# A change to a kernel

A Trainium2 kernel in Tile. Each change is traced through the code before it is run; then its result is given, and at the end why.

## The inputs

From the reference program:

~~~python
D_MODEL = 1024
BATCH = 1
SEQ = 1024
DEPTH = 1
SSD_EXPAND = 2
D_INNER = SSD_EXPAND * D_MODEL
SSD_HEAD_DIM = 64
SSD_HEADS = D_INNER // SSD_HEAD_DIM
SSD_GROUPS = 4
SSD_HEADS_PER_GROUP = SSD_HEADS // SSD_GROUPS
SSD_STATE = 128
SSD_CONV = 4
SSD_CHUNK = 128
SSD_CONV_DIM = D_INNER + 2 * SSD_GROUPS * SSD_STATE
MLA_HEADS = 16
MLA_Q_LORA = 256
MLA_KV_LORA = 128
MLA_NOPE = 64
MLA_ROPE = 32
MLA_QK_DIM = MLA_NOPE + MLA_ROPE
MLA_V_DIM = 64
MLA_WIDTH = MLA_HEADS * MLA_V_DIM
ROPE_THETA = 10000.0
ATTN_Q_BLOCK = 128
D_FF = 2816
FFN_CONV = 3
NORM_EPS = 1e-6
OFF_Z = D_INNER
OFF_XBC = OFF_Z + SSD_CONV_DIM
OFF_DT = OFF_XBC + SSD_HEADS
OFF_QA = OFF_DT + MLA_Q_LORA
OFF_KVA = OFF_QA + MLA_KV_LORA
OFF_KR = OFF_KVA + MLA_ROPE
IN_COLS = OFF_KR + 2 * D_MODEL
kernel_name = "hybrid_ssd_mla_gated_convffn"
~~~

The reference program's inputs, by name, type and shape:

~~~text
x: float32 [1, 1024, 1024]
norm_mix_g: float32 [1, 1024]
w_in: float32 [1, 1024, 7616]
conv_ssd_w: float32 [1, 4, 3072]
conv_ssd_b: float32 [1, 3072]
dt_bias: float32 [1, 32]
a_log: float32 [1, 32]
d_skip: float32 [1, 32]
ssd_norm_g: float32 [1, 2048]
w_ssd_proj: float32 [1, 2048, 1024]
q_a_norm_g: float32 [1, 256]
w_uq: float32 [1, 256, 1536]
kv_a_norm_g: float32 [1, 128]
w_ukv: float32 [1, 128, 2048]
q_norm_g: float32 [1, 96]
k_norm_g: float32 [1, 96]
w_mla_proj: float32 [1, 1024, 1024]
gate_b: float32 [1, 2048]
w_o: float32 [1, 1024, 1024]
norm_ffn_g: float32 [1, 1024]
w_up: float32 [1, 1024, 5632]
conv_ffn_w: float32 [1, 3, 5632]
conv_ffn_b: float32 [1, 5632]
w_down: float32 [1, 2816, 1024]
~~~

## The kernel

This version passes the check below. Parts that the changes do not touch are left out, as marked.

~~~python
from contextlib import ExitStack
import numpy as np
import concourse.bass as bass
import concourse.tile as tile
from concourse import mybir
from concourse._compat import with_exitstack
F32 = mybir.dt.float32
F32R = mybir.dt.float32r
I32 = mybir.dt.int32
AF = mybir.ActivationFunctionType
ALU = mybir.AluOpType
AX = mybir.AxisListType
PSUM = bass.MemoryType.PSUM
P = 128
T = 1024
NT = T // P
D = 1024
KD = D // P
# ... lines 19 to 21 left out
GROUPS = 4
MH = 16
FFT = 22
# ... lines 25 to 28 left out
CG_GATEB = CG_CONVB + 24
CG_SSDG = CG_GATEB + 16
CG_DSKIP = CG_SSDG + 16
# ... lines 32 to 42 left out
NCOL = CG_KR + 32
# ... lines 44 to 47 left out
PACE = (
# ... lines 49 to 60 left out
def tile_hybrid_layer(ctx: ExitStack, tc: tile.TileContext, x, cols, cons, w_main, w_small, w_uq, w_ukv,
                      w_ssd, w_mla, w_o, w_up, w_down, out, pace=PACE):
    nc = tc.nc
    V, S, G, PE = nc.vector, nc.scalar, nc.gpsimd, nc.tensor
    const = ctx.enter_context(tc.tile_pool(name="const", bufs=1))
    dram = ctx.enter_context(tc.tile_pool(name="dram", bufs=1, space=bass.MemoryType.DRAM))
    wpool = ctx.enter_context(tc.tile_pool(name="wpool", bufs=2))
    lt = ctx.enter_context(tc.tile_pool(name="lt", bufs=3))
    hp = ctx.enter_context(tc.tile_pool(name="hp", bufs=16))
    pl = ctx.enter_context(tc.tile_pool(name="pl", bufs=2, space=PSUM))
# ... lines 71 to 78 stand in the diff
    x2_d = dram.tile([T, D], F32, name="x2_d")
    cl = const.tile([P, NCOL], F32, name="cl")
    cn = const.tile([P, NCON], F32, name="cn")
    ident = cn[:, CC_ID:CC_ID + 128]
    tri = cn[:, CC_TRI:CC_TRI + 128]
    ones = cn[:, CC_ONE:CC_ONE + 128]
    hgb = const.tile([P, 16], F32, name="hgb")
    hds = const.tile([P, 16], F32, name="hds")
    qg = const.tile([P, 1], F32, name="qg")
# ... lines 88 to 91 left out
    def col(c):
        return cl[:, c:c + 1]
    def hs_(half):
        return slice(half * 512, half * 512 + 512)
    def rsqrt_mean(dst, ss, n):
# ... lines 97 to 100 left out
        V.tensor_scalar(dst.bitcast(I32), v.bitcast(I32), 1, None, op0=ALU.logical_shift_right)
        V.tensor_scalar(dst.bitcast(I32), dst.bitcast(I32), -1.0, float(0x5F3759DF), op0=ALU.mult, op1=ALU.add)
        for _ in range(3):
# ... lines 104 to 114 left out
    def raw_load(src, k, s, raw):
        nc.sync.dma_start(out=raw, in_=src[k * P:(k + 1) * P, s])
        return raw
    def ordered_split(raw):
        t = act_tile()
        a, v = last(mybir.EngineType.Activation), last(mybir.EngineType.DVE)
        S.copy(t[:, 0, :], raw)
        behind(a)
        V.tensor_sub(t[:, 1, :], raw, t[:, 0, :].bitcast(F32))
        behind(v)
        return t
    def split(raw, hi, lo, eng=None):
        S.copy(hi, raw)
        (eng or V).tensor_sub(lo, raw, hi.bitcast(F32))
    w_eng = [G]
    def load_split(src, n, hi, lo):
        raw = wpool.tile([P, 512], F32, name="wraw", bufs=2)[:, 0:n]
        nc.sync.dma_start(out=raw, in_=src)
        split(raw, hi, lo, w_eng[0])
    def load_w(src, shape):
        hi = wpool.tile(shape, F32R, name="whi")
        lo = wpool.tile(shape, F32R, name="wlo")
        n = shape[1] // 2
        for j in range(2):
            s = slice(j * n, (j + 1) * n)
            flat = "p a b -> p (a b)"
            load_split(src[:, s, :].rearrange(flat), 512, hi[:, s, :].rearrange(flat), lo[:, s, :].rearrange(flat))
        return hi, lo
    def mm3(ps, a, b, first, last, **more):
        (ah, al), (bh, bl) = a, b
        PE.matmul(ps, lhsT=ah, rhs=bh, start=first, stop=False, **more)
# ... lines 146 to 173 stand in the diff
    def act_tile():
        return hp.tile([P, 2, 512], F32R, name="h")
    def load_act(src, r0, s):
        raw = lt.tile([P, 512], F32, name="lt")
        nc.sync.dma_start(out=raw, in_=src[r0:r0 + P, s])
        t = act_tile()
        split(raw, t[:, 0, :], t[:, 1, :])
        return t
    def steps(ws, acts, ps, ks, n):
        for k in ks:
            hi, lo = ws[k // KD]
            mm3(ps, (hi[:, k % KD, :], lo[:, k % KD, :]), (acts[k][:, 0, :], acts[k][:, 1, :]), k == 0, k == n - 1)
            yield True
    def lin_tile():
        return pl.tile([P, 512], F32, name="lin")
    def drain(gens):
        for g in gens:
            for _ in g:
# ... lines 192 to 194 left out
    def advance(n):
        while n > 0 and background:
            r = next(background[0], None)
            if r is None:
                background.pop(0)
            elif not r:
# ... lines 201 to 207 left out
    def flush(left=0):
        while len(background) > left:
            for _ in background[0]:
                assert _
            background.pop(0)
    def norm(tiles, outs, pool, ss=None, junk=None, group=1, alternate=None):
        for i0 in range(0, 4, group):
            st = pool.tile([P, 4, group], F32, name="nst")
            for i in range(group):
                if ss is not None:
                    V.tensor_reduce(st[:, 0, i:i + 1], ss[:, i0 + i, :], axis=AX.X, op=ALU.add)
                elif i % 2:
# ... lines 220 to 223 left out
                yield
            v, r, a = st[:, 1, :], st[:, 2, :], st[:, 3, :]
            V.tensor_scalar(v, st[:, 0, :], 1.0 / D, EPS, op0=ALU.mult, op1=ALU.add)
            V.tensor_scalar(r.bitcast(I32), v.bitcast(I32), 1, None, op0=ALU.logical_shift_right)
            V.tensor_scalar(r.bitcast(I32), r.bitcast(I32), -1.0, float(0x5F3759DF), op0=ALU.mult, op1=ALU.add)
            yield
            for _ in range(3):
# ... lines 231 to 233 left out
                yield
# ... lines 235 to 261 left out
    def gate_tile(ct):
        w = gate0[0] if ct == 0 else load_w(w_main[40 + ct], [P, KD, P])
        for half in range(2):
# ... lines 265 to 268 left out
            gt = lt.tile([P, 512], F32, name="lt")
# ... lines 270 to 276 left out
    staged = []
# ... lines 278 to 281 left out
    def z_tiles(*cts):
        ws = [load_w(w_main[ct], [P, KD, P]) for ct in cts]
        i = 0
        for half in range(2):
# ... lines 286 to 298 left out
                zt = lt.tile([P, 512], F32, name="lt")
# ... lines 300 to 307 left out
    bp = bctx.enter_context(tc.tile_pool(name="bp", bufs=1))
    bps = bctx.enter_context(tc.tile_pool(name="bps", bufs=2, space=PSUM))
    with tc.tile_pool(name="ap", bufs=2) as apool, tc.tile_pool(name="bls", bufs=4, space=PSUM) as bls:
# ... lines 311 to 314 left out
        ws = [(bp.tile([P, 2, 448], F32R, name="shi", bufs=4), bp.tile([P, 2, 448], F32R, name="slo", bufs=4))
# ... lines 316 to 318 left out
        nc.sync.dma_start(out=cl[:, 0:CG_CONVW], in_=cols[:, 0:CG_CONVW])
        nc.sync.dma_start(out=cn, in_=cons[:, 0:NCON])
        raws = []
        def small_load(k):
            raws.append(apool.tile([P, 448], F32, name="wsraw", bufs=3) if k % 5 > 1 else
                        wpool.tile([P, 512], F32, name="wraw", bufs=2)[:, 0:448])
            nc.sync.dma_start(out=raws[k], in_=w_small[:, k, :])
# ... lines 326 to 329 left out
        nc.sync.dma_start(out=cl[:, CG_CONVW:NCOL], in_=cols[:, CG_CONVW:NCOL])
        def small_split(k):
            hi, lo = ws[k // 2]
            S.copy(hi[:, k % 2, :], raws[k])
            G.tensor_sub(lo[:, k % 2, :], raws[k], hi[:, k % 2, :].bitcast(F32))
            if k + 5 < KD:
                small_load(k + 5)
        ss = bp.tile([P, 2, NT], F32, name="lss")
        def small(half, k, banks):
            hi, lo = ws[k // 2]
            for i in range(4):
                tk = slice(i * P, (i + 1) * P)
                mm3(banks[i][:, :448], (h[half][k][:, 0, tk], h[half][k][:, 1, tk]), (hi[:, k % 2, :], lo[:, k % 2, :]),
                    k == 0, k == KD - 1)
        for _ in range(WARM):
            PE.transpose(bps.tile([P, 512], F32, name="tps")[:, 0:P], ident, ident)
        n0, n1 = [norm(xs[i:i + 4], xs[i:i + 4], apool, junk=sq, group=4) for i in (0, 4)]
        for _ in range(4):
# ... lines 348 to 350 left out
        for half in range(2):
            tiles = xs[4 * half:4 * half + 4]
            banks = [bls.tile([P, 512], F32, name="bl") for _ in range(4)]
            for k in range(KD):
                if half:
                    fill()
                h[half].append(transposed(tiles, k, CG_MIX, bps))
                if not half:
                    for _ in range(1 if 1 < k < 6 else 2):
                        next(n1)
                    if k + 1 < KD:
                        small_split(k + 1)
                    else:
                        gate0.append(load_w(w_main[40], [P, KD, P]))
# ... lines 365 to 370 left out
            small(half, KD - 1, banks)
            if not half:
                drain([n1])
                fill()
            for i in range(4):
                t = 4 * half + i
                S.copy(sm[:, t, :], banks[i][:, :448])
                junk = bp.tile([P, 384], F32, name="ljunk", bufs=1)
                S.activation(junk[:, 0:256], sm[:, t, 32:288], AF.Square, accum_out=ss[:, 0, t:t + 1])
                S.activation(junk[:, 256:384], sm[:, t, 288:416], AF.Square, accum_out=ss[:, 1, t:t + 1])
            if not half:
# ... lines 382 to 389 stand in the diff
    rsqrt_mean(rr[:, 1, :], ss[:, 1, :], 128)
    for half in range(2):
        ts_ = slice(4 * half, 4 * half + 4)
        V.tensor_tensor(sm[:, ts_, 32:288], sm[:, ts_, 32:288],
                        rr[:, 0, ts_].unsqueeze(2).broadcast_to([P, 4, 256]), op=ALU.mult)
        V.tensor_tensor(sm[:, ts_, 288:416], sm[:, ts_, 288:416],
                        rr[:, 1, ts_].unsqueeze(2).broadcast_to([P, 4, 128]), op=ALU.mult)
    for half in range(2):
        for b in range(3):
# ... lines 399 to 402 left out
            s = hs_(half)
# ... lines 404 to 406 left out
            V.scalar_tensor_tensor(dl, ps, g, dh.bitcast(F32), op0=ALU.mult, op1=ALU.subtract)
# ... lines 408 to 413 left out
    for tab, c0 in ((rq, CG_QR), (rk, CG_KR)):
        g1 = cl[:, c0:c0 + 16].unsqueeze(1).broadcast_to([P, NT, 16])
        g2 = cl[:, c0 + 16:c0 + 32].unsqueeze(1).broadcast_to([P, NT, 16])
        G.tensor_tensor(tab[:, 0], cos, g1, op=ALU.mult)
        G.tensor_tensor(tab[:, 1], sin, g2, op=ALU.mult)
        G.tensor_tensor(tab[:, 2], sin, g1, op=ALU.mult)
        G.tensor_tensor(tab[:, 3], cos, g2, op=ALU.mult)
    kr = sm[:, :, 416:448]
    sq = bq.tile([P, NT, 32], F32, name="krsq")
    V.tensor_tensor(sq, kr, kr, op=ALU.mult)
    V.tensor_reduce(krs, sq, axis=AX.X, op=ALU.add)
    tmp = bq.tile([P, NT, 16], F32, name="krtmp")
    G.tensor_tensor(krr[:, :, 0:16], kr[:, :, 0:16], rk[:, 0], op=ALU.mult)
    G.tensor_tensor(tmp, kr[:, :, 16:32], rk[:, 1], op=ALU.mult)
    G.tensor_tensor(krr[:, :, 0:16], krr[:, :, 0:16], tmp, op=ALU.subtract)
    G.tensor_tensor(krr[:, :, 16:32], kr[:, :, 0:16], rk[:, 2], op=ALU.mult)
    G.tensor_tensor(tmp, kr[:, :, 16:32], rk[:, 3], op=ALU.mult)
    G.tensor_tensor(krr[:, :, 16:32], krr[:, :, 16:32], tmp, op=ALU.add)
# ... lines 432 to 434 left out
    V.tensor_tensor(v, sm[:, :, 0:32], cl[:, CG_DTB:CG_DTB + 32].unsqueeze(1).broadcast_to([P, NT, 32]),
                    op=ALU.add)
    V.tensor_scalar(e, v, -1.0, None, op0=ALU.mult)
    V.tensor_tensor(e, e, v, op=ALU.min)
    S.activation(e, e, AF.Exp)
    V.tensor_scalar(u, e, 2.0, None, op0=ALU.add)
    V.reciprocal(u, u)
    V.tensor_tensor(e, e, u, op=ALU.mult)
    V.tensor_tensor(u, e, e, op=ALU.mult)
# ... lines 444 to 446 left out
    V.scalar_tensor_tensor(dtt, dtt, 1.0, e, op0=ALU.add, op1=ALU.mult)
    V.tensor_scalar(v, v, 0.0, None, op0=ALU.max)
    V.scalar_tensor_tensor(dtt, dtt, 2.0, v, op0=ALU.mult, op1=ALU.add)
    ea = bq.tile([P, HEADS], F32, name="ea")
    S.activation(ea, cl[:, CG_ALOG:CG_ALOG + 32], AF.Exp)
# ... lines 452 to 464 left out
    V.tensor_scalar(dtt, dtt, 0.5, None, op0=ALU.mult)
# ... lines 466 to 468 left out
    for half in range(2):
# ... lines 470 to 476 left out
    with tc.tile_pool(name="cp", bufs=2) as cp, tc.tile_pool(name="pss", bufs=4, space=PSUM) as pss, \
            tc.tile_pool(name="psv", bufs=2, space=PSUM) as psv:
# ... lines 479 to 489 left out
        def qkv_steps(pr):
            lo = cp.tile([P, 640], F32R, name="wql", bufs=1)
# ... lines 492 to 559 left out
        def maxima(pr, half, hd):
# ... lines 561 to 576 left out
            mc = mcol[hd][:, 0:P:32]
# ... lines 578 to 587 left out
        def key_block(pr, half, j, hd, accs):
# ... lines 589 to 599 left out
            if j == 0:
                accs.append(cp.tile([P, 512], F32, name="acc"))
# ... lines 602 to 610 left out
        def output(pr, half, accs, pv):
# ... lines 612 to 620 left out
            r0 = 4 * (2 * pr + half)
# ... lines 622 to 637 left out
        def attention():
# ... lines 639 to 652 left out
            units = 0
# ... lines 654 to 691 left out
    with tc.tile_pool(name="dp", bufs=2) as dp, tc.tile_pool(name="psx", bufs=1, space=PSUM) as psx, \
            tc.tile_pool(name="psy", bufs=1, space=PSUM) as psy:
# ... lines 694 to 697 left out
        for raw in craws:
# ... lines 699 to 776 left out
        def ssd_state(g, c, inp, st):
            hs = slice(8 * g, 8 * g + 8)
            _, _, _, xde, bt = inp
# ... lines 780 to 789 left out
        def ssd_output(g, c, inp, st):
            abc, seg, xdt, _, _ = inp
# ... lines 792 to 804 left out
            if (g, c) != (GROUPS - 2, NT - 1):
# ... lines 806 to 809 left out
            V.scalar_tensor_tensor(x[:, :, cs], zts.pop(0), 0.5, x[:, :, cs], op0=ALU.mult, op1=ALU.mult)
        sums = {}
        squared = [None]
        def ssd_squares(g, c):
            if c % 4 == 0:
                sums[g, c // 4] = dp.tile([P, 512], F32, name="sqs")
            sq = dp.tile([P, 4, P], F32, name="sq_", bufs=1)
            S.activation(sq, chan[g][:, :, c * P:(c + 1) * P], AF.Square)
            G.tensor_tensor(sq[:, 0:2, :], sq[:, 0:2, :], sq[:, 2:4, :], op=ALU.add)
            G.tensor_tensor(sums[g, c // 4][:, (c % 4) * P:(c % 4 + 1) * P], sq[:, 0, :], sq[:, 1, :], op=ALU.add)
            squared[0] = behind(None)
        def ssd_steps(g):
            st = None
            nxt = ssd_inputs(g, 0)
            yield
            for c in range(NT):
                inp = nxt
                nst = None
                if c < NT - 1:
# ... lines 829 to 831 left out
                    yield
                    nxt = ssd_inputs(g, c + 1)
                    yield
# ... lines 835 to 838 left out
                yield
        def ssd_finish(g, half):
            x, s = chan[g], hs_(half)
            if half:
                ssd_squares(g, NT - 1)
                yield
            np_ = psy.tile([P, 512], F32, name="np_")
            for i in range(4):
                PE.matmul(np_[:, i:i + 1], lhsT=sums[g, half][:, i * P:(i + 1) * P], rhs=ones[:, 0:1],
                          start=True, stop=True)
            rr = dp.tile([P, 4], F32, name="grr")
            rsqrt_mean(rr, np_[:, 0:4], 512)
            yield
            yield
            np_ = psy.tile([P, 512], F32, name="np_")
            for i in range(4):
                PE.transpose(np_[:, i * P:(i + 1) * P], rr[:, i:i + 1].broadcast_to([P, P]), ident)
            for j in range(4):
# ... lines 857 to 884 stand in the diff
        def normalize(n):
            if stores:
                nc.sync.dma_start(out=stores[0][0], in_=stores[0][1])
                stores.pop()
            if loaded:
                raw, rb, dst = loaded.pop()
                G.tensor_tensor(raw, raw, rb, op=ALU.mult)
                behind(squared[0])
                stores.append((dst, raw))
            if n < 16:
                k, s = n // 2, hs_(n % 2)
# ... lines 896 to 898 left out
                for hd in range(2):
                    r0 = 4 * (2 * k + n % 2) + 2 * hd
                    nc.sync.dma_start(out=rb[64 * hd:64 * hd + 64, :],
                                      in_=l_d[r0:r0 + 2, :].rearrange("a b -> (a b)").partition_broadcast(64))
                loaded.append((raw, rb, at_d[k * P:(k + 1) * P, s]))
        def mla_tiles():
            at1 = []
            count = [0]
            def at1_step(j):
                if j % 4 == 2 and 6 <= j < 38:
                    at1.append(ordered_split(staged.pop(0)))
                if j % 4 == 0 and j < 32:
                    staged.append(raw_load(at_d, j // 4, hs_(1), lt.tile([P, 512], F32, name="lt")))
            def y_step(j):
                if 8 <= j < 16 and j % 2 == 0:
                    ya0[j // 2 - 4] = ordered_split(staged.pop(0))
                if 25 <= j:
                    ya0[j - 21] = ordered_split(staged.pop(0))
                if j < 24 and j % 2 == 0:
                    k = j // 2
# ... lines 919 to 925 stand in the diff
                gt = dp.tile([P, 512], F32, name="rb", bufs=3) if n % 5 < 3 else \
                    dp.tile([P, T], F32, name="chan", bufs=4)[:, 0:512]
                ps = lin_tile()
                for k, _ in enumerate(steps([w], (at, at1)[half], ps, range(KD), KD)):
                    if k == 2:
                        nc.gpsimd.dma_start(out=gt, in_=g_d[(8 + ct) * P:(9 + ct) * P, s])
                    if side:
                        side(count[0])
                    count[0] += 1
                    yield True
                V.scalar_tensor_tensor(gt, gt, 1.0, ps, op0=ALU.add, op1=ALU.mult)
                nc.sync.dma_start(out=m_d[ct * P:(ct + 1) * P, s], in_=gt)
            for ct in range(4):
                w = load_w(w_mla[ct], [P, KD, P])
# ... lines 940 to 942 left out
                    behind(name)
                yield from one(w, ct, 0, at1_step)
            for ct in range(4, 8):
                w = load_w(w_mla[ct], [P, KD, P])
                for half in range(2):
                    yield from one(w, ct, half, at1_step)
            count[0] = 0
            for ct in range(4):
# ... lines 951 to 957 stand in the diff
                for kk in range(KD):
                    while ya0[quarter_k(kk, 0)] is None:
                        yield False
                    quarter_step(ps, ws[i], ya0[quarter_k(kk, 0)], kk, True)
                    yield True
        abc_load(0)
        ls = dp.tile([P, P], F32, name="bt")
        lv = l_d.rearrange("r (c t) -> (r c) t", t=P)
        for n, _ in enumerate(conv_group(0)):
# ... lines 967 to 975 left out
        background.append(z_tiles(11))
        fins = []
        for g in range(GROUPS):
            if g + 1 < GROUPS:
# ... lines 980 to 984 left out
            for u, _ in enumerate(ssd_steps(g)):
                advance((u + 1) * n // 23 - u * n // 23)
                if (u % 2 or u == 0) and fins and next(fins[0], 0) == 0:
                    fins.pop(0)
                if u % 3 == 1 and (g < 2 or g == 2 and u < 5):
                    normalize(8 * g + u // 3)
                if u == 14:
                    fins.append(ssd_finish(g, 0))
            fins.append(ssd_finish(g, 1))
            if g + 1 < GROUPS:
                flush(1 if g < 2 else 0)
                later()
                if g == GROUPS - 2:
                    z_load((g + 1) * NT)
        w_eng[0] = V
        background.append(first_products())
        while fins:
            advance(4)
            if next(fins[0], 0) == 0:
                fins.pop(0)
# ... lines 1005 to 1008 left out
    up = upctx.enter_context(tc.tile_pool(name="up", bufs=1))
    tpctx = ExitStack()
    flat = "p a b -> p (a b)"
# ... lines 1012 to 1014 left out
    def w_raw(q, name=None):
        q.r1 = up.tile([P, KD, P], F32, name="ur1", bufs=2)
        q.r2 = up.tile([P, KD, P], F32, name="ur2", bufs=2)
        for raw, j in ((q.r1, q.j), (q.r2, FFT + q.j)):
# ... lines 1019 to 1021 left out
    def w_tiles(n, wide=True):
        if n < 2:
            return wpool.tile([P, KD, P], F32R, name="whi"), wpool.tile([P, KD, P], F32R, name="wlo")
        k = KD if wide else 4
        return (ux[0].tile([P, k, P], F32R, name=f"xhi{n}", bufs=1), ux[0].tile([P, k, P], F32R, name=f"xlo{n}", bufs=1))
    def w_split(raw, hl, eng):
        hi, lo = [t[:, 0:raw.shape[1], :].rearrange(flat) for t in hl]
        r = raw.rearrange(flat)
        S.copy(hi, r)
        eng.tensor_sub(lo, r, hi.bitcast(F32))
        return hl
    def w_first(q):
        q.a = w_split(q.r1, w_tiles(0), G)
    def w_sums(q, t=None, eng=G):
        q.s = t or up.tile([P, KD, P], F32, name="us", bufs=1)
        eng.tensor_tensor(q.s[:, 0:4, :], q.r2[:, 0:4, :], q.r2[:, 4:8, :], op=ALU.add)
        eng.tensor_tensor(q.s[:, 4:8, :], q.s[:, 0:4, :], q.r1[:, 0:4, :], op=ALU.subtract)
        if eng is G:
            w_sums_last(q, eng)
    def w_sums_last(q, eng):
        eng.tensor_tensor(q.r2[:, 0:4, :], q.r1[:, 0:4, :], q.r2[:, 0:4, :], op=ALU.subtract)
        eng.tensor_tensor(q.r1[:, 4:8, :], q.r1[:, 4:8, :], q.s[:, 4:8, :], op=ALU.subtract)
    def w_second(q, eng=None):
        q.b = w_split(q.s, w_tiles(1), eng or G)
# ... lines 1046 to 1052 left out
    with tc.tile_pool(name="ep", bufs=2) as ep:
        x2b = []
        with tc.tile_pool(name="em", bufs=2) as em:
# ... lines 1056 to 1068 left out
            def quarter(name, i, v, t, eng):
                hi, lo = [t[:, n, :].rearrange("p (i c) -> p i c", c=P) for n in range(2)]
                S.copy(hi, v)
                eng.tensor_sub(lo, v, hi.bitcast(F32))
                BQ[name][i] = t
            pairs = [Pair() for _ in range(3)]
# ... lines 1075 to 1077 left out
            def hp_tiles():
                return [act_tile().rearrange("p a (b c) -> p (a b) c", c=P) for _ in range(2)]
            def gates(ct, half):
                gt = em.tile([P, 512], F32, name="gt")
                nc.sync.dma_start(out=gt, in_=g_d[ct * P:(ct + 1) * P, hs_(half)])
                mt = em.tile([P, 512], F32, name="mt")
                nc.sync.dma_start(out=mt, in_=m_d[ct * P:(ct + 1) * P, hs_(half)])
                return gt, mt
            def merged(t, hl):
                hi, lo = hl[:, 0, :], hl[:, 1, :]
# ... lines 1088 to 1183 stand in the diff
                nc.sync.dma_start(out=bigs[half], in_=x[hs_(half), :].rearrange("(i p) c -> p i c", p=P))
            ms = ma + ml
            for half in range(2):
                s = hs_(half)
                if half:
                    m12 = [merged(mr[i], em.tile([P, 2, 512], F32R, name="mu", bufs=4)) for i in range(4)]
                    ms = m12 + m22
                    x0 = [x2b[0][:, i, :] for i in range(4)]
                    drain([norm(x0, x0, ep, x2ss[0], group=4)])
                big = bigs[half]
                x2b.append(big)
                sq4 = ep.tile([P, 4, 2], F32, name="sq4")
                x2ss.append(sq4)
                slot = 0
                nq = 0
                for ch in range(2):
                    banks = [bank6() for _ in range(4)]
# ... lines 1201 to 1208 stand in the diff
                            raw = wpool.tile([P, 512], F32, name="wraw", bufs=2)
                            nc.sync.dma_start(out=raw.rearrange("p (b c) -> p b c", c=256),
                                              in_=w_o[2 * ch:2 * ch + 2, n // 4, :, n % 4, :].rearrange("b p c -> p b c"))
                            split(raw, wh[:, k, :], wl[:, k, :], w_eng[0])
                        if not half and ch and n_ > 1:
                            if n_ == 2:
                                m22 = []
# ... lines 1216 to 1222 stand in the diff
                            w_sums(q, act_tile().rearrange("p a (b c) -> p (a b) c", c=P).bitcast(F32) if n_ else None)
                        if half and (ch, n_) == (1, 3):
                            q2.a = hp_tiles()
                            for n in range(2):
                                c = slice(n * 512, n * 512 + 512)
                                load_split(w_up[2][:, 4 * n:4 * n + 4, :].rearrange(flat), 512,
                                           q2.a[0].rearrange(flat)[:, c], q2.a[1].rearrange(flat)[:, c])
                        for i in range(4):
                            tk = slice(i * P, (i + 1) * P)
                            for k in range(2):
                                m = ms[2 * kp + k]
                                mm3(banks[i], (m[:, 0, tk], m[:, 1, tk]), (wh[:, k, :], wl[:, k, :]),
                                    n_ == 0 and k == 0, n_ == 3 and k == 1)
                            if n_ == 3:
                                V.tensor_tensor(big[:, i, qs], banks[i], big[:, i, qs], op=ALU.add)
                                junk = em.tile([P, 512], F32, name="mt")
                                S.activation(junk, big[:, i, qs], AF.Square, accum_out=sq4[:, i, ch:ch + 1])
# ... lines 1240 to 1243 left out
                            if half and i % 2 and slot > 5 and nq < KD:
                                quarter("11" if nq < 4 else "21", nq % 4, h2_raw(nq, 0), act_tile(), G)
# ... lines 1246 to 1249 left out
        f_d = dram.tile([FFT // 2, P, 7, 512], F32, name="f_d")
        even = []
        def product(ps, hl, c0, name, first, last):
            hi, lo = hl
            for i in range(4):
                b = BQ[name][i]
                mm3(ps, (hi[:, c0 + i, :], lo[:, c0 + i, :]), (b[:, 0, :], b[:, 1, :]), first and i == 0, last and i == 3,
                    skip_group_check=True)
                yield True
        def p12(q, x=None):
            q.x = x or lin_tile()
            q.y = bank6()
            yield from product(q.x, q.a, 0, "11", True, True)
            yield from product(q.y, q.a, 4, "21", True, True)
        def gate_row(q):
            q.ug = up.tile([P, T + 2], F32, name="ug", bufs=2)
            G.memset(q.ug[:, 0:2], 0.0)
        def c11(q):
            s1 = lt.tile([P, 512], F32, name="lt")
            S.copy(s1, q.x)
            V.tensor_tensor(q.ug[:, 2:514], q.y, s1, op=ALU.add)
        def p5(q, z=None):
            q.z = bank6()
            drain([product(q.z, q.b, 0, "t1", True, True)])
            q.q = lt.tile([P, 512], F32, name="lt") if z is None else z
            S.copy(q.q, q.z)
        def p6(q):
            drain([product(q.x, q.b, 4, "t2", False, True)])
            q.s2 = lt.tile([P, 512], F32, name="lt")
            S.copy(q.s2, q.x)
        def p7(q):
            drain([product(q.x, q.c, 0, "t3", False, True)])
        def value_row(q):
            q.uv = ux[0].tile([P, T + 2], F32, name="uv", bufs=2)
            G.memset(q.uv[:, 0:2], 0.0)
# ... lines 1285 to 1287 left out
        def conv_begin(q, kind, u, half):
            c = bank6()
            ct = kind * FFT + q.j
# ... lines 1291 to 1325 left out
        def totals(q, eng=G):
            kp = q.j // 2
# ... lines 1328 to 1333 left out
            def raw():
                if q.j == FFT - 1:
                    return lt.tile([P, 512], F32, name="lt")
# ... lines 1337 to 1360 left out
        def low(left=0):
            while len(late) > left:
                lo, v, hi, name, i, t = late.pop(0)
                V.tensor_sub(lo, v, hi.bitcast(F32))
                BQ[name][i] = t
        def job(name, i, v, t, minuend=None, subtrahend=None):
            if minuend is not None:
                V.tensor_tensor(v, minuend, subtrahend, op=ALU.subtract)
            hi, lo = [t[:, n, :].rearrange("p (i c) -> p i c", c=P) for n in range(2)]
# ... lines 1370 to 1404 left out
        st = up.tile([P, KD, P], F32R, name="us", bufs=1)
# ... lines 1406 to 1415 left out
        V.tensor_tensor(q0.q, q0.x, q0.q, op=ALU.add)
# ... lines 1417 to 1420 left out
        V.tensor_tensor(q1.q, q1.x, q1.q, op=ALU.add)
# ... lines 1422 to 1438 left out
    s1 = lt.tile([P, 512], F32, name="lt")
# ... lines 1440 to 1453 left out
    for half, c in enumerate(begun):
# ... lines 1455 to 1516 left out
        before, q = q, nx
    def first_high(k):
# ... lines 1519 to 1523 left out
        for raw, tile in ((a, act_tile), (b, tq)):
            hi, lo = [tile().rearrange(rows) for _ in range(2)]
# ... lines 1526 to 1528 left out
        for hi, lo, raw in first[k]:
# ... lines 1530 to 1544 left out
    t = lt.tile([P, 512], F32, name="lt")
# ... lines 1546 to 1553 left out
    for half in (1, 0):
# ... lines 1555 to 1561 left out
    with tc.tile_pool(name="fp", bufs=1) as fp:
# ... lines 1563 to 1572 left out
        def stored(half, ch, t, i=slice(0, 4)):
            o = out[hs_(half), ch * 512:ch * 512 + 512].rearrange("(i p) c -> p i c", p=P)
            nc.sync.dma_start(out=o[:, i, :], in_=t[:, i, :])
        def acts(k, n):
            a = raw_a()
            nc.sync.dma_start(out=a, in_=f_d[k][:, n:n + 2, :])
            return split_pair(a.rearrange(rows), act_tile)
# ... lines 1580 to 1591 left out
        def split_two(pieces):
            hi, lo = [tq().rearrange(rows) for _ in range(2)]
# ... lines 1594 to 1632 left out
        for i, (n, k) in enumerate(blocks):
# ... lines 1634 to 1648 left out
            a0, a1, b0, b1 = ready[n, k]
# ... lines 1650 to 1652 left out
            waiting.append((a1, b1, n < 2 and k == 0, n != 1 and k == nk - 1))
# ... lines 1654 to 1658 left out
            while waiting:
                products(yb, *waiting.pop(0), range(2, 4) if n == 0 and k == 2 else range(4))
# ... lines 1661 to 1725 left out
        np.eye(P, dtype=f),
# ... lines 1727 to 1745 left out
def kernel(**inputs):
# ... lines 1747 to 1750 left out
    for name, v in _layout(inputs).items():
        arrays[f"in_{name}"] = v
        args.append(nc.dram_tensor(f"in_{name}", v.shape, F32, kind="ExternalInput").ap())
# ... lines 1754 to 1758 left out
~~~

## The check

Each version is built for the chip and then run in the instruction-level simulator with its race detector on. The run must end, and the outputs must be finite and agree with the reference within bounds. A version can fail by a data race, a semaphore race, a deadlock, NaN or inf, wrong values, a read of memory that it has not written, or a refusal by the build. The simulator fills memory that was never written with NaN and refuses most reads of bytes that still belong to an earlier tile. Tile gives a tile its slot at its first write; tiles of one tag take their slots in the order in which the code first writes them, while other ready work may be reordered; a deadlock over slots is found when the kernel is built.

## Change 1, to the kernel above

~~~diff
--- before.py
+++ after.py
@@ -71,8 +71,7 @@
     ac_d = dram.tile([NT, HEADS, P], F32, name="ac_d")
     at_d = dram.tile([D, T], F32, name="at_d")
     l_d = dram.tile([4 * MH, 256], F32, name="l_d")
-    y_d = dram.tile([2 * D, 512], F32, name="y_d")
-    t_d = {n: dram.tile([D, 512], F32, name=f"t_d{n}") for n in ("s1", "s2", "s3", "s4", "22")}
+    y_d = dram.tile([2 * D, T], F32, name="y_d")
     z_d = dram.tile([2 * D, T], F32, name="z_d")
     g_d = dram.tile([2 * D, T], F32, name="g_d")
     m_d = dram.tile([D, T], F32, name="m_d")
@@ -146,28 +145,21 @@
         PE.matmul(ps, lhsT=ah, rhs=bl, start=False, stop=False, **more)
         PE.matmul(ps, lhsT=al, rhs=bh, start=False, stop=last, **more)
     def quarter_k(kk, h):
-        return 8 * (kk // 4) + 4 * (kk // 2 % 2) + 2 * h + kk % 2
+        return 8 * (kk // 4) + 4 * h + kk % 4
     def quarter_w(ct, h, kp):
-        return w_ssd[ct, kp].rearrange("p (g h j) c -> h p g (j c)", h=2, j=2)[h]
+        return w_ssd[ct, kp][:, 4 * h:4 * h + 4, :].rearrange("p a b -> p (a b)")
     def quarter_raw(ct, h):
         raws = [wpool.tile([P, 512], F32, name="wraw", bufs=2) for _ in range(2)]
         for kp, raw in enumerate(raws):
-            nc.sync.dma_start(out=raw.rearrange("p (g c) -> p g c", c=256), in_=quarter_w(ct, h, kp))
+            nc.sync.dma_start(out=raw, in_=quarter_w(ct, h, kp))
         return raws
-    def quarter_split(raws, minus=False):
+    def quarter_split(raws):
         f = "p a b -> p (a b)"
         hi, lo = [wpool.tile([P, KD, P], F32R, name=w).rearrange(f) for w in ("whi", "wlo")]
         n = 1024 // len(raws)
         for k, raw in enumerate(raws):
-            h, l = hi[:, n * k:n * k + n], lo[:, n * k:n * k + n]
-            if minus:
-                S.mul(h, raw, -1.0)
-                V.scalar_tensor_tensor(l, raw, -1.0, h.bitcast(F32), op0=ALU.mult, op1=ALU.subtract)
-            else:
-                split(raw, h, l)
+            split(raw, hi[:, n * k:n * k + n], lo[:, n * k:n * k + n])
         return [v.rearrange("p (a b) -> p a b", b=P) for v in (hi, lo)]
-    def load_q(ct, h):
-        return quarter_split(quarter_raw(ct, h))
     def quarter_step(ps, w, t, kk, first):
         mm3(ps, (w[0][:, kk, :], w[1][:, kk, :]), (t[:, 0, :], t[:, 1, :]), first and kk == 0, kk == KD - 1,
             skip_group_check=True)
@@ -382,8 +374,6 @@
                 G.tensor_scalar(hgb, cl[:, CG_GATEB:CG_GATEB + 16], 0.5, None, op0=ALU.mult)
                 G.tensor_scalar(hds, cl[:, CG_DSKIP:CG_DSKIP + 16], 0.5, None, op0=ALU.mult)
                 G.tensor_scalar(qg, col(CG_QG), QSCALE, None, op0=ALU.mult)
-                minus = cl[:, CG_SSDG:CG_SSDG + 16].rearrange("p (g j) -> p g j", j=4)[:, :, 2:4]
-                G.tensor_scalar(minus, minus, -1.0, None, op0=ALU.mult)
                 start_end = len(nc.cur_bb.bb.instructions)
     rr = bp.tile([P, 2, NT], F32, name="lrr")
     rsqrt_mean(rr[:, 0, :], ss[:, 0, :], 256)
@@ -857,28 +847,13 @@
                 V.scalar_tensor_tensor(x[:, j, s], x[:, j, s], col(CG_SSDG + 4 * g + j), np_,
                                        op0=ALU.mult, op1=ALU.mult)
                 r0 = (4 * g + j) * P
-                if half == 0 and g == GROUPS - 1:
+                if g == GROUPS - 1 and half == 0:
                     t = act_tile()
                     split(x[:, j, s], t[:, 0, :], t[:, 1, :])
                     ya0[4 * g + j] = t
-                elif half == 0:
-                    nc.sync.dma_start(out=y_d[r0:r0 + P, :], in_=x[:, j, s])
-            def form(v, *names, **more):
-                for n in names:
-                    (nc.gpsimd if more else nc.sync).dma_start(
-                        out=t_d[n][2 * g * P:2 * (g + 1) * P, :].rearrange("(j p) t -> p j t", p=P), in_=v, **more)
-            a1, a2 = x[:, 0:2, s], x[:, 2:4, s]
-            if half == 0:
-                form(a1, "s2", "s3", "s4")
-                yield
-                yield
-                form(a2, "s4", accum_op=ALU.add)
-            else:
-                form(a1, "s1")
-                form(a2, "22")
-                form(a1, "s3", "s2", "s4", accum_op=ALU.add)
-                yield
-                form(a2, "s1", "s2", "s4", accum_op=ALU.add)
+                else:
+                    nc.sync.dma_start(out=y_d[r0:r0 + P, s], in_=x[:, j, s])
+            if half:
                 finished[0] = g + 1
             yield
         loaded, stores = [], []
@@ -919,7 +894,7 @@
                     raw = dp.tile([P, 512], F32, name="nb") if 4 <= k < 6 else \
                         dp.tile([P, 8, P], F32, name="abc", bufs=3).rearrange("p a b -> p (a b)")[:, 0:512] if k > 8 else \
                         lt.tile([P, 512], F32, name="lt")
-                    staged.append(raw_load(y_d, k, slice(0, 512), raw))
+                    staged.append(raw_load(y_d, k, hs_(0), raw))
             def one(w, ct, half, side=None):
                 s = hs_(half)
                 n = turn[0] = turn[0] + 1
@@ -951,7 +926,7 @@
                 yield from one(load_w(w_mla[ct], [P, KD, P]), ct, 1, y_step)
             ya0[11] = ordered_split(staged.pop(0))
         def first_products():
-            ws = [load_q(i, 0) for i in range(2)]
+            ws = [quarter_split(quarter_raw(i, 0)) for i in range(2)]
             for i in range(2):
                 ps = lin_tile()
                 head.append(ps)
@@ -1088,96 +1063,114 @@
                 S.mul(hi, t, 0.5)
                 V.scalar_tensor_tensor(lo, t, 0.5, hi.bitcast(F32), op0=ALU.mult, op1=ALU.subtract)
                 return hl
-            def gated(gm, c, t, minus=False):
+            def gated(gm, c, t):
                 gt, mt = gm
                 V.scalar_tensor_tensor(gt, gt, 1.0, c, op0=ALU.add, op1=ALU.mult)
-                if minus:
-                    V.tensor_tensor(t, mt, gt, op=ALU.subtract)
-                else:
-                    V.tensor_tensor(t, gt, mt, op=ALU.add)
-            def raw_q(t, ct, h, **more):
+                V.tensor_tensor(t, gt, mt, op=ALU.add)
+                return t
+            def raw_q(t, ct, h):
                 for kp in range(2):
-                    (nc.gpsimd if more else nc.sync).dma_start(
-                        out=t[:, 4 * kp:4 * kp + 4, :].rearrange("p (g j) c -> p g (j c)", j=2),
-                        in_=quarter_w(ct, h, kp), **more)
+                    nc.sync.dma_start(out=t[:, 512 * kp:512 * kp + 512], in_=quarter_w(ct, h, kp))
             merge = len(nc.cur_bb.bb.instructions)
             e1, e2 = [ep.tile([P, 4, D], F32, name="x2") for _ in range(2)]
-            e1 = e1.rearrange("p i (k c) -> p i k c", c=P)
-            ur = [up.tile([P, KD, P], F32, name=f"ur{n}", bufs=2) for n in (1, 1, 2, 2)]
+            sums = e2.rearrange("p i (k c) -> p (i k) c", c=512)
             us = [em.tile([P, 2, 512], F32, name="mu", bufs=4) for _ in range(4)]
             mr = [em.tile([P, 512], F32, name="mr", bufs=4) for _ in range(4)]
+            mc = [t[:, n * 512:n * 512 + 512] for t in [up.tile([P, T + 2], F32, name="ug", bufs=2) for _ in range(2)]
+                  for n in range(2)]
             X = head + [bank6() for _ in range(2)]
             Z = [None] * 4
             ma, ml = [], []
-            units = [(p, i) for p in (1, 2, 3, 7, 6, 5, 4) for i in range(4)]
-            source = {3: "s4", 7: "s3", 6: "s2", 5: "s1", 4: "22"}
-            following = {2: 3, 3: 7, 7: 6, 6: 5, 5: 4}
-            ws, raws, gm, forms, fresh = {}, {}, {}, {n: [] for n in source}, []
+            units = [(p, i) for p in (1, 2, 7, 6, 5, 3, 4) for i in range(4)]
+            sources = [(p, kk) for p in (7, 6, 5, 3, 4) for kk in range(KD)]
+            ws, raws, fresh, gm, forms = {}, {}, {}, {}, {n: [] for n in (7, 6, 5, 3, 4)}
             forms[1], forms[2] = [[ya0[quarter_k(kk, h)] for kk in range(KD)] for h in range(2)]
-            plus = dict(accum_op=ALU.add)
+            plain = {1: (0, 0), 2: (0, 1), 3: (4, 1)}
+            other = {7: (4, 0), 6: (0, 0), 5: (4, 1), 4: (0, 1)}
             def weights_raw(n):
                 if n < len(units):
                     p, i = units[n]
-                    if p < 4:
-                        raws[p, i] = quarter_raw(i + 4 if p == 3 else i, 0 if p == 1 else 1)
+                    if p in plain:
+                        raws[n] = quarter_raw(plain[p][0] + i, plain[p][1])
+                    else:
+                        raws[n] = up.tile([P, KD, P], F32, name=f"ur{1 + n % 2}", bufs=2).rearrange(flat)
+                        raw_q(raws[n], other[p][0] + i, other[p][1])
             def weights(n):
                 if n < len(units):
                     p, i = units[n]
-                    r = raws[p, i] if p < 4 else [(ur[i] if p == 5 else e1[:, i]).rearrange(flat)]
-                    ws[p, i] = quarter_split(r, p in (2, 6))
+                    r, e = raws[n], e1[:, i]
                     if p == 7:
-                        raw_q(e1[:, i], i, 0, **plus)
+                        V.tensor_tensor(e, e, r, op=ALU.subtract)
                     elif p == 6:
-                        raw_q(e1[:, i], i, 1, **plus)
+                        V.tensor_tensor(e, e, r, op=ALU.add)
+                    elif p in (5, 4):
+                        V.tensor_tensor(r, r, e, op=ALU.subtract)
+                    ws[n] = quarter_split(r if p in plain else [r if p < 6 else e])
+            def acts_raw(m):
+                if m < len(sources):
+                    p, kk = sources[m]
+                    h, half = {7: (0, 1), 6: (1, 1), 5: (0, 0), 3: (1, 0), 4: (1, 1)}[p]
+                    fresh[m] = raw_load(y_d, quarter_k(kk, h), hs_(half), lt.tile([P, 512], F32, name="lt"))
+                    if p == 7:
+                        raw_load(y_d, quarter_k(kk, 0), hs_(0), sums[:, kk])
+            def acts(m):
+                p, kk = sources[m]
+                r, t = sums[:, kk], fresh[m]
+                if p == 7:
+                    V.tensor_tensor(r, r, t, op=ALU.subtract)
+                elif p == 6:
+                    V.tensor_tensor(r, t, r, op=ALU.subtract)
+                elif p == 5:
+                    V.tensor_tensor(t, r, t, op=ALU.add)
+                elif p == 3:
+                    V.tensor_tensor(t, t, r, op=ALU.subtract)
+                forms[p].append(ordered_split(r if p > 5 else t))
             def finish_unit(p, i):
-                c, d, f = us[i][:, 0, :], us[i][:, 1, :], e2[:, i, 0:512]
+                c, d, f = us[i][:, 0, :], us[i][:, 1, :], mc[i]
                 if p == 1:
                     S.copy(c, X[i])
                 elif p == 2:
                     V.tensor_tensor(c, Z[i], c, op=ALU.add)
-                elif p == 3:
-                    S.copy(f, Z[i])
-                    gated(gm[i], c, c)
-                    ma.append(merged(c, em.tile([P, 2, 512], F32R, name="ma", bufs=4)))
                 elif p == 6:
                     S.copy(d, X[i])
                 elif p == 5:
-                    S.copy(c, X[i])
-                    V.tensor_tensor(f, X[i], f, op=ALU.add)
-                    V.tensor_tensor(c, Z[i], c, op=ALU.add)
+                    S.copy(f, X[i])
+                    V.tensor_tensor(f, Z[i], f, op=ALU.add)
+                elif p == 3:
+                    ma.append(merged(gated(gm[i], c, c), em.tile([P, 2, 512], F32R, name="ma", bufs=4)))
                 elif p == 4:
-                    gated(gm[i], f, f, True)
-                    ml.append(merged(f, act_tile()))
                     V.tensor_tensor(d, Z[i], d, op=ALU.add)
+            def second_quadrant(i, gm):
+                ml.append(merged(gated(gm, X[i], mr[i]), act_tile()))
             for i in range(2):
                 finish_unit(1, i)
             weights_raw(2)
             weights(2)
             weights_raw(3)
+            for i in range(4):
+                raw_q(e1[:, i], 4 + i, 1)
             for n in range(2, len(units)):
                 p, i = units[n]
                 weights(n + 1)
                 weights_raw(n + 2)
-                while fresh:
-                    forms[following[units[n - 1][0]]].append(ordered_split(fresh.pop(0)))
-                if p in following:
-                    v = t_d[source[following[p]]]
-                    for k in ((0, 1, 2), (3, 4, 5), (6, 7), ())[i]:
-                        fresh.append(raw_load(v, k, slice(0, 512), lt.tile([P, 512], F32, name="lt")))
-                if p == 2:
-                    raw_q(e1[:, i], i + 4, 1)
-                    raw_q(e1[:, i], i + 4, 0, **plus)
-                elif p == 7:
-                    raw_q(ur[i], i + 4, 0)
-                    raw_q(ur[i], i, 0, **plus)
-                if p in (3, 4):
-                    gm[i] = gates(i if p == 3 else 4 + i, 0)
-                if p in (2, 3, 7):
+                for m in range(2 * n - 8, 2 * n - 6):
+                    if 0 <= m < len(sources):
+                        acts(m)
+                for m in range(2 * n - 6, 2 * n - 4):
+                    if m >= 0:
+                        acts_raw(m)
+                if p == 3:
+                    gm[i] = gates(i, 0)
+                elif p == 4 and i < 2:
+                    gm[4 + i] = gates(4 + i, 0)
+                if p in (2, 7):
                     Z[i] = bank6()
-                b = X[i] if p in (1, 6, 5) else Z[i]
+                b = X[i] if p in (1, 6, 5, 3) else Z[i]
                 for kk in range(KD):
-                    quarter_step(b, ws[p, i], forms[p][kk], kk, p in (1, 2, 3, 7))
+                    quarter_step(b, ws[n], forms[p][kk], kk, p in (1, 2, 7))
                 finish_unit(p, i)
+                if p == 4 and i < 2:
+                    second_quadrant(i, gm[4 + i])
             merge_end = len(nc.cur_bb.bb.instructions)
             bigs = [ep.tile([P, 4, D], F32, name="x2") for _ in range(2)]
             for half in range(2):
@@ -1201,8 +1194,15 @@
                     qs = slice(ch * 512, (ch + 1) * 512)
                     for n_, kp in enumerate((2, 3, 0, 1) if half else range(4)):
                         if not half:
-                            c = us[n_][:, ch, :]
-                            gated(gates(n_ if ch else n_ + 4, 1), c, mr[n_] if ch else c, ch == 1)
+                            if ch == 0 and n_ < 2:
+                                second_quadrant(2 + n_, gates(6 + n_, 0))
+                                ms = ma + ml
+                            else:
+                                i = 2 * ch + n_ - 2
+                                if i < 4:
+                                    gated(gates(4 + i, 1), mc[i], mc[i])
+                            if ch:
+                                gated(gates(n_, 1), us[n_][:, 1, :], mr[n_])
                         wh, wl = [wpool.tile([P, 2, 512], F32R, name=n) for n in ("whi", "wlo")]
                         for k in range(2):
                             n = 2 * kp + k
@@ -1216,7 +1216,7 @@
                                 w_raw(q0)
                                 w_raw(q1)
                             for i in range(2 * n_ - 4, 2 * n_ - 2):
-                                m22.append(merged(us[i][:, 0, :], em.tile([P, 2, 512], F32R, name="ma", bufs=4)))
+                                m22.append(merged(mc[i], em.tile([P, 2, 512], F32R, name="ma", bufs=4)))
                         if half and ch and n_ in (0, 2):
                             q = pairs[n_ // 2]
                             q.a = w_split(q.r1, hp_tiles(), V)
~~~

### Trace

1. The diff, in order.
- `y_d` grows to `[2 * D, T]`, and the `t_d` scratch tensors go.
- `quarter_k`, `quarter_w`, `quarter_raw` change the K quartering. `quarter_split` loses `minus`, and `load_q` goes.
- The negation of `CG_SSDG` columns goes.
- `ssd_finish` loses the accumulating DMAs and stores `x[:, j, s]` to `y_d` under a new condition.
- `y_step` reads `hs_(0)`, and `first_products` calls `quarter_split(quarter_raw(i, 0))`.
- The merge computes sums in SBUF: `e1`, `sums` (in `e2`), `mc` (tag `ug`), `ur1`/`ur2`, `X`, `Z`, a new order of `p`.
- In the output projection, gating moves to `second_quadrant` and `mc[i]`, and `m22` merges `mc[i]`.

2. K indices. `quarter_k(kk, h)` is `8 * (kk // 4) + 4 * h + kk % 4`. For h=0 it gives 0..3, 8..11; for h=1 it gives 4..7, 12..15. `quarter_w` takes blocks `4h..4h+3` of `w_ssd[ct, kp]`, and raw `kp` lands at `512 * kp`, so weight block kk meets the same K tile. The old pair of functions also used position 4g+2h+j within 8, so the order in `w_ssd` is the plain one.

3. Signs. Does dropping the negation unbalance anything? It negated gains j=2,3 (old h=1), and `p in (2, 6)` negated weights to match. Both leave together, and so does the `minus` of `gated`. `quarter_split` now has only `split`.

4. Algebra, with A(r,h) weights and B(h,half) activations. `e1` starts as A22. For p=7, `e - r` = A22-A21, and sums become B11-B12. For p=6, e = A22-A21+A11 and r = B22-B11+B12. For p=5, weights are A21-A11 and activations B12+B22. For p=3, weights are A22 and activations B21-B22+B11-B12. For p=4, weights are A12-e and activations B22.
X collects P1+P6+P5+P3, which expands to A21B11+A22B21 = C21. `f` = P1+P6+P5+P7 = A21B12+A22B22 = C22. `d` = P1+P6+P7+P4 = C12. `c` = P1+P2 = C11. The products are right as formulas.

5. Flags and banks. `quarter_step(..., p in (1, 2, 7))` sets `start` for p=1,2,7 only. X continues over 6, 5, 3, and Z over 7 then 4. `finish_unit(5, i)` reads Z while it still holds P7 alone, because the order is 7, 6, 5, 3, 4. A `start` clears bits of the whole bank, but each X[i] and Z[i] is a bank of its own. The accumulation survives the reads between.

6. Act slots. Form 7 is built at n=4..7 (`2 * n - 8` = 0 at n=4), after p=1 ends at n=3 and frees eight of the sixteen `h` slots. Form 6 comes at n=8..11 after p=2, form 5 at 12..15, form 3 at 16..19, form 4 at 20..23, each before its unit. `acts_raw` runs one n earlier, two raws at a time against three `lt` slots. No cycle over slots appears.

7. Weight slots. At n=2 `weights(3)` precedes `weights_raw(4)`; the raws of p=7, 6, 5 and 4 alternate `ur1`/`ur2`. The subtraction writes `r` in place, then `quarter_split([r])` reads it. All operands are fp32 in SBUF on VectorE. `gated(gm, X[i], mr[i])` has one PSUM input, which the Trainium skill's PSUM page permits.

8. Who writes `y_d` before the new reads? In `ssd_finish`:
`if g == GROUPS - 1 and half == 0:` makes an `act_tile` and sets `ya0[4 * g + j] = t`; only `else:` does `nc.sync.dma_start(out=y_d[r0:r0 + P, s], in_=x[:, j, s])`.
With g=0, half=0: rows 0..511, columns 0..511 are stored. With g=2, half=0: K tiles 8..11 are stored. With g=3, half=1: tiles 12..15, columns 512..1023 are stored. With g=3, half=0: tiles 12..15, columns 0..511 go to `ya0` alone. Old code read K tiles below 12 only (`y_step`, k = j // 2 < 12) and took group 3 into its forms through `t_d` directly from `x`.

9. Are those tiles read? `acts_raw` maps p=3 to `(1, 0)`, so it loads `y_d, quarter_k(kk, 1), hs_(0)`.
- kk=0: K tile 4, columns 0..511, written by g=1.
- kk=3: K tile 7, written.
- kk=4: K tile 12, columns 0..511, written by no printed line.
- kk=7: K tile 15, the same.
These are m=28..31, loaded at n=17 and 18, the second and third units of p=5. p=7, 6, 5, 4 are clean: (0,·) reaches tiles 0..3, 8..11, and (1,1) reads columns 512..1023, all stored. Could an unprinted line store the rest? None is shown, and the unchanged program had no reader for those rows.

10. What the loads carry. The DRAM bytes hold the simulator's NaN fill. If the DMA copies it into the `lt` tile, `V.tensor_tensor(t, t, r, op=ALU.subtract)` gives NaN, and `ordered_split` makes hi and lo NaN. At p=3 `quarter_step` with kk=4..7 would then put NaN into every column of X[0..3]. `second_quadrant` passes X into `mr` and `ml`, and the projection would spread it to every first-half token row. No schedule avoids this, since no write exists to be ordered. It is not an overwritten tile: `y_d` has one owner.

11. The gating counts. With `i = 2 * ch + n_ - 2`: ch=0, n_=2,3 give i=0,1; ch=1, n_=0..3 give i=0,1,2,3. So `mc[0]` and `mc[1]` pass through `gated(gates(4 + i, 1), mc[i], mc[i])` twice, and `if i < 4` never excludes anything. C22's first two tiles become g(gc+m)+m before `m22`. This is a second certain fault, finite and later.

12. `ms = ma + ml` is redone at n_=0 and 1, so all eight entries exist by n_=3, and `ms[4]`, `ms[5]` by n_=2. X[2], X[3] stay live into ch=0; `banks` need four slots, which the Z banks leave. The body of `bank6` is not printed. `ug` is reused after `m22`, as far as printed lines show.

13. Weighing. The unwritten quarter of `y_d` is met first, at form 3, and is certain. Double gating comes later and would give finite wrong values. Because unwritten bytes are NaN-filled rather than a foreign tile's bytes, the expected first sign is NaN in the subtraction or the product, with a direct unwritten-read report as the nearest alternative.

Verdict before the run: it produces NaN or inf (chance of passing: 2 in 100).

### Result

The version produced NaN or inf.

~~~text
NonfiniteError: y_d_75 has 65536 nan elements, 100%
~~~

## Trying a fix

Steps 8 to 10 found it: `y_d_75` is the scratch `y_d`, and 65536 elements, 100%, are one whole 128 by 512 load from the unstored group 3 first half. The store must join `ya0`. Step 11's double gating needs `4 * ch`.

~~~diff
--- before.py
+++ after.py
@@ -852,6 +852,5 @@
                     split(x[:, j, s], t[:, 0, :], t[:, 1, :])
                     ya0[4 * g + j] = t
-                else:
-                    nc.sync.dma_start(out=y_d[r0:r0 + P, s], in_=x[:, j, s])
+                nc.sync.dma_start(out=y_d[r0:r0 + P, s], in_=x[:, j, s])
             if half:
                 finished[0] = g + 1
@@ -1199,5 +1198,5 @@
                                 ms = ma + ml
                             else:
-                                i = 2 * ch + n_ - 2
+                                i = 4 * ch + n_ - 2
                                 if i < 4:
                                     gated(gates(4 + i, 1), mc[i], mc[i])
~~~

Every group now stores both halves, so form 3 finds K tiles 12 to 15 written. The new index gates `mc[0]` to `mc[3]` once each, and 4 and 5 are excluded by `i < 4`. Four extra stores need no new tile. The remaining risk is a slot or bank conflict through unprinted lines such as `bank6`; the product formulas and the `h` and `lt` counts close on paper. Chance of passing: 88 in 100.

The patched version passed the check.

The run confirms the two hunks together; neither was tested alone, and the patched version was not run on a chip. By the code they cure both faults: the four added stores supply rows that form 3 reads, and each of `mc[0]` to `mc[3]` is gated once. The stores add DMA traffic, the loads of those rows wait for them, and so does a later tile in the slot of `x`; nothing of the change is given up. The pass also shows that no slot or bank conflict through the left-out lines stops the build or the run.

## Why change 1 failed

The deciding rule is that bytes must be written before they are read; it comes from the code and the stated NaN fill. The old kernel skipped the same store safely: `y_step` stopped at k below 12, and group 3 reached its forms from `x` through `t_d`. By the code, a chip would multiply whatever that DRAM held and give a wrong result (not run).

The trace in hindsight. The verdict before the run was right, and steps 8 and 9 decided it by pairing the store's condition with the new p=3 load. The counts m=28 to 31 and n=17, 18 recount correctly.

Step 13 is false in "the expected first sign is NaN in the subtraction or the product": the message names `y_d_75` itself. Its "unwritten quarter of `y_d`" is also wrong: 512 of 2048 rows by 512 of 1024 columns is one eighth.

Step 11's second fault recounts correctly. `2 * ch + n_ - 2` gives 0, 1 and then 0 to 3, so `mc[0]` and `mc[1]` are gated twice. The patched version has `4 * ch + n_ - 2`, giving 0, 1 and then 2 to 5; the effect of this fault alone was not run.

Steps 5 and 12 rested partly on the unprinted `bank6`. The pass found no bank fault there, but it does not show how the banks are assigned.

To carry over. When a change lets a scratch tensor replace another route for data, list every tile index the new loop reads and match each to a store whose condition runs. A branch that kept one group's half out of `y_d` was safe just because nothing read those rows and columns back from `y_d`.
